# Layer-norm reciprocal root moved to a token-per-partition layout, with a diagonal extraction on VectorE and a spreading matmul back into PSUM

A Trainium2 kernel in raw Bass, reviewed for correctness before it was run.

## The reference

~~~python
import jax, jax.numpy as jnp
from jax import lax
import numpy as np
D_MODEL = 1024
BATCH = 1
SEQ = 256
DEPTH = 2
DEC_BATCH = 8
DEC_SEQ = 4
PAST_LEN = 2048
PAGE_SIZE = 128
D_MIX = D_MODEL
D_A = D_MIX // 4
D_B = D_MIX // 4
D_C = D_MIX // 4
D_D = D_MIX - D_A - D_B - D_C
CONV_A_W = 31
CONV_C_W = 3
CHUNK = 128
N_HEADS_B = 4
HD_B = D_B // N_HEADS_B
POOL_WINDOWS = (2, 4, 8, 16)
N_POOL_GROUPS = 4
POOL_GC = D_D // N_POOL_GROUPS
POOL_PAST = 15
D_IN = 2 * D_A + 2 * D_B + 3 * D_C + D_D
SPLIT_POINTS = (D_A, 2 * D_A, 2 * D_A + D_B, 2 * D_A + 2 * D_B, 2 * D_A + 2 * D_B + D_C,
                2 * D_A + 2 * D_B + 2 * D_C, 2 * D_A + 2 * D_B + 3 * D_C)
D_FF = (7 * D_MODEL) // 2
N_EXPERTS = 8
TOP_K = 2
MOE_BLOCK = 128
N_DENSE = (DEPTH + 1) // 2
N_MOE = DEPTH // 2
ALPHA = (2.0 * DEPTH) ** 0.25
BETA = (8.0 * DEPTH) ** -0.25
LN_EPS = 1e-5
kernel_name = "hymba_conv_gmlp_pool_deepnorm_decode"
def layer_norm(x, g, b):
    xf = x.astype(jnp.float32)
    mu = jnp.mean(xf, axis=-1, keepdims=True)
    var = jnp.mean(jnp.square(xf - mu), axis=-1, keepdims=True)
    return ((xf - mu) * lax.rsqrt(var + LN_EPS) * g + b).astype(x.dtype)
def causal_depthwise_conv(past, cur, w):
    width, ch = w.shape
    ext = jnp.concatenate([past, cur], axis=1)
    y = lax.conv_general_dilated(ext, w[:, None, :].astype(ext.dtype), window_strides=(1,),
                                 padding='VALID', dimension_numbers=('NWC', 'WIO', 'NWC'),
                                 feature_group_count=ch)
    return y, ext[:, ext.shape[1] - (width - 1):]
def chunk_gmlp(u, v, w_s, b_s):
    bsz, L, _ = v.shape
    n_chunks = -(-L // CHUNK)
    pad = n_chunks * CHUNK - L
    vp = jnp.pad(v, ((0, 0), (0, pad), (0, 0))).reshape(bsz, n_chunks, CHUNK, N_HEADS_B, HD_B)
    mask = jnp.tril(jnp.ones((CHUNK, CHUNK), dtype=bool))
    ws = jnp.where(mask[None], w_s, 0)
    s = jnp.einsum('hij,bcjhd->bcihd', ws, vp) + jnp.transpose(b_s)[None, None, :, :, None]
    s = s.reshape(bsz, n_chunks * CHUNK, D_B)[:, :L]
    return u * s
def pool_mixer(past, cur, w_pool, scale, start_pos):
    bsz, L, _ = cur.shape
    ext = jnp.concatenate([past, cur], axis=1)
    cs = jnp.pad(jnp.cumsum(ext.astype(jnp.float32), axis=1), ((0, 0), (1, 0), (0, 0)))
    end = cs[:, POOL_PAST + 1:]
    pos = (start_pos + jnp.arange(L)).astype(jnp.float32)
    means = []
    for g, w in enumerate(POOL_WINDOWS):
        sl = slice(g * POOL_GC, (g + 1) * POOL_GC)
        start = cs[:, POOL_PAST + 1 - w:POOL_PAST + 1 - w + L, sl]
        count = jnp.minimum(pos + 1.0, float(w))[None, :, None]
        means.append((end[..., sl] - start) / count)
    mean = jnp.concatenate(means, axis=-1)
    d = (mean - cur.astype(jnp.float32)).astype(cur.dtype).reshape(bsz, L, N_POOL_GROUPS, POOL_GC)
    y = jnp.einsum('blgc,gcd->blgd', d, w_pool).reshape(bsz, L, D_D) * scale
    return y, ext[:, ext.shape[1] - POOL_PAST:]
def dense_swiglu(h, w_gate, w_up, w_down):
    return (jax.nn.silu(h @ w_gate) * (h @ w_up)) @ w_down
def moe_swiglu(h, w_router, w_gate, w_up, w_down):
    T, D = h.shape
    logits = (h @ w_router).astype(jnp.float32)
    top_logit, top_e = lax.top_k(logits, TOP_K)
    gates = jax.nn.softmax(top_logit, axis=-1).astype(h.dtype)
    n_assign = T * TOP_K
    flat_e = top_e.reshape(-1)
    order = jnp.argsort(flat_e)
    sorted_e = flat_e[order]
    sorted_tok = (order // TOP_K).astype(jnp.int32)
    counts = jnp.bincount(flat_e, length=N_EXPERTS).astype(jnp.int32)
    padded = (counts + MOE_BLOCK - 1) // MOE_BLOCK * MOE_BLOCK
    pad_end = jnp.cumsum(padded)
    pad_start = pad_end - padded
    start = jnp.cumsum(counts) - counts
    dest = pad_start[sorted_e] + (jnp.arange(n_assign, dtype=jnp.int32) - start[sorted_e])
    cap = (-(-n_assign // MOE_BLOCK) + N_EXPERTS) * MOE_BLOCK
    n_blocks = cap // MOE_BLOCK
    slot_tok = jnp.full((cap,), T, dtype=jnp.int32).at[dest].set(sorted_tok)
    block_e = jnp.minimum(
        jnp.searchsorted(pad_end, jnp.arange(n_blocks, dtype=jnp.int32) * MOE_BLOCK, side='right'),
        N_EXPERTS - 1)
    h_pad = jnp.concatenate([h, jnp.zeros((1, D), h.dtype)], axis=0)
    def expert_block(args):
        tok, e = args
        xb = h_pad[tok]
        return (jax.nn.silu(xb @ w_gate[e]) * (xb @ w_up[e])) @ w_down[e]
    y_slots = lax.map(expert_block, (slot_tok.reshape(n_blocks, MOE_BLOCK), block_e))
    y_assign = y_slots.reshape(cap, D)[dest]
    w_assign = gates.reshape(-1)[order]
    return jnp.zeros((T, D), h.dtype).at[sorted_tok].add(y_assign * w_assign[:, None])
def trunk(x, past_a, past_c, past_d, start_pos, p):
    bsz, L, _ = x.shape
    h = layer_norm(x, p['ln_in_g'], p['ln_in_b'])
    end_pos = start_pos + L
    n_cur = end_pos - ((end_pos - 1) // CHUNK) * CHUNK
    outs_a, outs_c, outs_d, outs_v = [], [], [], []
    for i in range(DEPTH):
        z = h @ p['w_in'][i]
        a_val, a_gate, b_u, b_v, c_x, c_b, c_c, d_in = jnp.split(z, SPLIT_POINTS, axis=-1)
        a_glu = a_val * jax.nn.sigmoid(a_gate)
        a_conv, buf_a = causal_depthwise_conv(past_a[i], a_glu, p['conv_a_w'][i])
        y_a = jax.nn.silu(layer_norm(a_conv + p['conv_a_b'][i], p['ln_a_g'][i], p['ln_a_b'][i]))
        u = jax.nn.gelu(b_u, approximate=False)
        v = layer_norm(jax.nn.gelu(b_v, approximate=False), p['ln_v_g'][i], p['ln_v_b'][i])
        y_b = chunk_gmlp(u, v, p['w_s'][i], p['b_s'][i])
        c_conv, buf_c = causal_depthwise_conv(past_c[i], c_c * c_x, p['conv_c_w'][i])
        y_c = c_b * c_conv
        y_d, buf_d = pool_mixer(past_d[i], d_in, p['w_pool'][i], p['pool_scale'][i], start_pos)
        mix = jnp.concatenate([y_a, y_b, y_c, y_d], axis=-1) @ p['w_out'][i]
        h = layer_norm(ALPHA * h + mix, p['ln_mix_g'][i], p['ln_mix_b'][i])
        flat = h.reshape(bsz * L, D_MODEL)
        j = i // 2
        if i % 2 == 0:
            f = dense_swiglu(flat, p['w_ff_gate'][j], p['w_ff_up'][j], p['w_ff_down'][j])
        else:
            f = moe_swiglu(flat, p['w_router'][j], p['w_e_gate'][j], p['w_e_up'][j], p['w_e_down'][j])
        h = layer_norm(ALPHA * h + f.reshape(bsz, L, D_MODEL), p['ln_ffn_g'][i], p['ln_ffn_b'][i])
        outs_a.append(buf_a)
        outs_c.append(buf_c)
        outs_d.append(buf_d)
        outs_v.append(v[:, L - n_cur:])
    return h, jnp.stack(outs_a), jnp.stack(outs_c), jnp.stack(outs_d), jnp.stack(outs_v)
def setup_inputs(seed: int = 0) -> dict:
    key = jax.random.key(seed)
    ks = list(jax.random.split(key, 40))
    def nrm(idx, shape, scale):
        return jax.random.normal(ks[idx], shape, jnp.float32) * scale
    return {
        'x_prompt': nrm(0, (BATCH, SEQ, D_MODEL), 1.0),
        'x_sample': nrm(1, (DEC_BATCH, DEC_SEQ, D_MODEL), 1.0),
        'state_conv_a': nrm(2, (DEPTH, DEC_BATCH, CONV_A_W - 1, D_A), 0.5),
        'state_conv_c': nrm(3, (DEPTH, DEC_BATCH, CONV_C_W - 1, D_C), 1.0),
        'state_pool_d': nrm(4, (DEPTH, DEC_BATCH, POOL_PAST, D_D), 1.0),
        'ln_in_g': 1.0 + nrm(5, (D_MODEL,), 0.05),
        'ln_in_b': nrm(6, (D_MODEL,), 0.02),
        'w_in': nrm(7, (DEPTH, D_MODEL, D_IN), D_MODEL ** -0.5),
        'conv_a_w': nrm(8, (DEPTH, CONV_A_W, D_A), CONV_A_W ** -0.5),
        'conv_a_b': nrm(9, (DEPTH, D_A), 0.02),
        'ln_a_g': 1.0 + nrm(10, (DEPTH, D_A), 0.05),
        'ln_a_b': nrm(11, (DEPTH, D_A), 0.02),
        'ln_v_g': 1.0 + nrm(12, (DEPTH, D_B), 0.05),
        'ln_v_b': nrm(13, (DEPTH, D_B), 0.02),
        'w_s': nrm(14, (DEPTH, N_HEADS_B, CHUNK, CHUNK), CHUNK ** -0.5),
        'b_s': 1.0 + nrm(15, (DEPTH, N_HEADS_B, CHUNK), 0.05),
        'conv_c_w': nrm(16, (DEPTH, CONV_C_W, D_C), CONV_C_W ** -0.5),
        'w_pool': nrm(17, (DEPTH, N_POOL_GROUPS, POOL_GC, POOL_GC), POOL_GC ** -0.5),
        'pool_scale': 1.0 + nrm(18, (DEPTH, D_D), 0.05),
        'w_out': nrm(19, (DEPTH, D_MIX, D_MODEL), BETA * D_MIX ** -0.5),
        'ln_mix_g': 1.0 + nrm(20, (DEPTH, D_MODEL), 0.05),
        'ln_mix_b': nrm(21, (DEPTH, D_MODEL), 0.02),
        'w_ff_gate': nrm(22, (N_DENSE, D_MODEL, D_FF), D_MODEL ** -0.5),
        'w_ff_up': nrm(23, (N_DENSE, D_MODEL, D_FF), D_MODEL ** -0.5),
        'w_ff_down': nrm(24, (N_DENSE, D_FF, D_MODEL), BETA * D_FF ** -0.5),
        'w_router': nrm(25, (N_MOE, D_MODEL, N_EXPERTS), D_MODEL ** -0.5),
        'w_e_gate': nrm(26, (N_MOE, N_EXPERTS, D_MODEL, D_FF), D_MODEL ** -0.5),
        'w_e_up': nrm(27, (N_MOE, N_EXPERTS, D_MODEL, D_FF), D_MODEL ** -0.5),
        'w_e_down': nrm(28, (N_MOE, N_EXPERTS, D_FF, D_MODEL), BETA * D_FF ** -0.5),
        'ln_ffn_g': 1.0 + nrm(29, (DEPTH, D_MODEL), 0.05),
        'ln_ffn_b': nrm(30, (DEPTH, D_MODEL), 0.02),
    }
def reference(x_prompt, x_sample, state_conv_a, state_conv_c, state_pool_d,
              ln_in_g, ln_in_b, w_in, conv_a_w, conv_a_b, ln_a_g, ln_a_b, ln_v_g, ln_v_b,
              w_s, b_s, conv_c_w, w_pool, pool_scale, w_out, ln_mix_g, ln_mix_b,
              w_ff_gate, w_ff_up, w_ff_down, w_router, w_e_gate, w_e_up, w_e_down,
              ln_ffn_g, ln_ffn_b):
    p = dict(ln_in_g=ln_in_g, ln_in_b=ln_in_b, w_in=w_in, conv_a_w=conv_a_w, conv_a_b=conv_a_b,
             ln_a_g=ln_a_g, ln_a_b=ln_a_b, ln_v_g=ln_v_g, ln_v_b=ln_v_b, w_s=w_s, b_s=b_s,
             conv_c_w=conv_c_w, w_pool=w_pool, pool_scale=pool_scale, w_out=w_out,
             ln_mix_g=ln_mix_g, ln_mix_b=ln_mix_b, w_ff_gate=w_ff_gate, w_ff_up=w_ff_up,
             w_ff_down=w_ff_down, w_router=w_router, w_e_gate=w_e_gate, w_e_up=w_e_up,
             w_e_down=w_e_down, ln_ffn_g=ln_ffn_g, ln_ffn_b=ln_ffn_b)
    bsz = x_prompt.shape[0]
    dt = x_prompt.dtype
    zero_a = jnp.zeros((DEPTH, bsz, CONV_A_W - 1, D_A), dt)
    zero_c = jnp.zeros((DEPTH, bsz, CONV_C_W - 1, D_C), dt)
    zero_d = jnp.zeros((DEPTH, bsz, POOL_PAST, D_D), dt)
    y_prompt, conv_a_prompt, conv_c_prompt, pool_d_prompt, chunk_v_prompt = trunk(
        x_prompt, zero_a, zero_c, zero_d, 0, p)
    y_sample, conv_a_sample, conv_c_sample, pool_d_sample, chunk_v_sample = trunk(
        x_sample, state_conv_a, state_conv_c, state_pool_d, PAST_LEN, p)
    return (y_prompt, y_sample, conv_a_prompt, conv_c_prompt, pool_d_prompt, chunk_v_prompt,
            conv_a_sample, conv_c_sample, pool_d_sample, chunk_v_sample)
_drawn_inputs = setup_inputs
def setup_inputs(seed=0):
    import zlib
    import numpy as np
    out = dict(_drawn_inputs(seed))
    spreads = {}
    factors = {'conv_a_b': 3.331,
     'ln_a_g': 3.493,
     'ln_a_b': 15.333,
     'ln_v_b': 2.868,
     'b_s': 3.555,
     'pool_scale': 3.773}
    for name, (base, spread) in spreads.items():
        noise = np.random.default_rng([zlib.crc32(name.encode()), seed]).standard_normal(out[name].shape)
        drawn = base * np.exp(spread * noise) if base else spread * noise
        out[name] = __import__('jax').numpy.asarray(drawn.astype(out[name].dtype))
    for name, factor in factors.items():
        out[name] = (out[name] * factor).astype(out[name].dtype)
    return out
~~~

## The kernel before

This version passed the check below.

Parts that the change does not touch are left out, as marked.

~~~python
from contextlib import ExitStack
import numpy as np
import concourse.bass as bass
from concourse import mybir
ALU = mybir.AluOpType
ACT = mybir.ActivationFunctionType
AX_X = mybir.AxisListType.X
F32 = mybir.dt.float32
I32 = mybir.dt.int32
P = 128
DEPTH, D_MODEL, SEQ, DEC_BATCH, DEC_SEQ = 2, 1024, 256, 8, 4
N_SAMPLE = DEC_BATCH * DEC_SEQ
TOKENS = SEQ + N_SAMPLE
KB = D_MODEL // P
MB = 2
TAPS_A, TAPS_C, POOL_PAST = 31, 3, 15
PAST_A, PAST_C = TAPS_A - 1, TAPS_C - 1
HEADS, CHUNK = 4, 128
D_FF, N_EXPERTS = 3584, 8
FB = D_FF // P
ALPHA = (2.0 * DEPTH) ** 0.25
LN_EPS = 1e-5
TT = 3
TILE_ROWS = [P, P, TOKENS - 2 * P]
SLOTS = 7
FPC = 4
CH = KB * FPC * P
GROUPS = FB // FPC
CPI = 3 * GROUPS
assert CPI % SLOTS == 0
W = 104
MAX_EXTRA = 2 * TOKENS // (W + 1)
LEVELS = (TOKENS - 1) // W
CAND = LEVELS * N_EXPERTS
N_ITEMS = N_EXPERTS + MAX_EXTRA + 1
LEN_A = PAST_A + SEQ + DEC_BATCH * (PAST_A + DEC_SEQ)
LEN_C = PAST_C + SEQ + DEC_BATCH * (PAST_C + DEC_SEQ)
LEN_D = POOL_PAST + SEQ + DEC_BATCH * (POOL_PAST + DEC_SEQ)
VEC = [("conv_a_w", TAPS_A * MB), ("conv_a_b", MB), ("ln_a_g", MB), ("ln_a_b", MB), ("ln_v_g", MB),
       ("ln_v_b", MB), ("conv_c_w", TAPS_C * MB), ("pool_scale", MB), ("ln_mix_g", KB),
       ("ln_mix_b", KB), ("ln_ffn_g", KB), ("ln_ffn_b", KB)]
VEC_LAYER = sum(n for _, n in VEC)
VEC_ALL = 2 * KB + DEPTH * VEC_LAYER
CST = [("ident", P), ("before", P), ("inv_count", MB * TOKENS), ("slot", W), ("rank8", N_EXPERTS),
       ("valid", TT), ("extra_no", MAX_EXTRA), ("earlier", CAND * CAND), ("cand_expert", CAND),
       ("cand_level", CAND)]
CST_ALL = sum(n for _, n in CST)
Z_BLOCKS = [2, 3, 0, 1, 6, 7, 4, 5, 14, 15, 12, 13, 8, 9, 10, 11]
Z_CHUNKS = [0, 1, 3, 2]
Z_BY_ACT = [0, 1, 4, 5, 6, 7, 8, 9, 10, 11]
Z_BY_DVE = [2, 3, 12, 13, 14, 15]
LNS = ["in", "v0", "a0", "mix0", "ffn0", "v1", "a1", "mix1", "ffn1"]
LN_BLOCKS = {n: (MB if n[0] in "va" else KB) for n in LNS}
LN_AT = {n: sum(LN_BLOCKS[m] for m in LNS[:i]) for i, n in enumerate(LNS)}
def vec_at(name, layer=None):
    if layer is None:
        return {"ln_in_g": 0, "ln_in_b": KB}[name]
    at = 2 * KB + layer * VEC_LAYER
# ... lines 59 to 70 left out
def build(nc, t_in, t_out):
    ctx = ExitStack()
    with ctx:
        def sb(name, shape, dt=F32):
            return ctx.enter_context(nc.sbuf_tensor(name, shape, dt))
        def sem(name):
            return ctx.enter_context(nc.semaphore(name))
        ring = [sb(f"ring{i}", [P, CH]) for i in range(SLOTS)]
        h = sb("h", [P, KB, TOKENS])
        r = sb("r", [P, KB, TOKENS])
        ybuf = sb("ybuf", [P, KB * TOKENS])
        ext_a = sb("ext_a", [P, MB, LEN_A])
        ext_c = sb("ext_c", [P, MB, LEN_C])
        ext_d = sb("ext_d", [P, MB, LEN_D])
        work = sb("work", [P, FB * TOKENS])
        vec = sb("vec", [P, VEC_ALL])
        cst = sb("cst", [P, CST_ALL])
        ones = sb("ones", [P, P])
        ones_mix = sb("ones_mix", [P, P])
        ones_model = sb("ones_model", [P, P])
        ws_t = sb("ws_t", [P, DEPTH, HEADS, CHUNK])
        ws_s = sb("ws_s", [N_SAMPLE, DEPTH, HEADS, N_SAMPLE])
        bs = sb("bs", [P, DEPTH, MB, TOKENS])
        w_pool = sb("w_pool", [P, DEPTH, MB, P])
        w_router = sb("w_router", [P, KB, N_EXPERTS])
        var_eps = sb("var_eps", [P, TOKENS])
        rstd = sb("rstd", [P, TOKENS])
        minus_half = sb("minus_half", [P, TOKENS])
        table = sb("table", [1, 1 + MAX_EXTRA], I32)
        bank = [ctx.enter_context(nc.psum_tensor(f"bank{i}", [P, 512], F32)) for i in range(8)]
        def part(buf, at, *dims):
            n = int(np.prod(dims))
            v = buf[:, at:at + n]
            if len(dims) == 2:
                v = v.rearrange("p (a b) -> p a b", a=dims[0])
            if len(dims) == 3:
                v = v.rearrange("p (a b c) -> p a b c", a=dims[0], b=dims[1])
            return v, at + n
        at = 0
        acc_a, at = part(work, at, MB, TOKENS)
        sig, at = part(work, at, MB, TOKENS)
        gv, at = part(work, at, MB, TOKENS)
        vn, at = part(work, at, MB, TOKENS)
# ... lines 114 to 152 left out
        tab_f, at = part(ybuf, at, 1 + MAX_EXTRA)
        assert at <= KB * TOKENS
        def const(name, dims=None):
            a, n = cst_at(name)
            v = cst[:, a:a + n]
            return v.rearrange("p (a b) -> p a b", a=dims) if dims else v
        ident = const("ident")
        before = const("before")
        ring_in = [sem(f"ring_in{i}") for i in range(SLOTS)]
        x_in, vec_in, cst_in, par_in = sem("x_in"), sem("vec_in"), sem("cst_in"), sem("par_in")
        past_a, past_c, past_d = sem("past_a"), sem("past_c"), sem("past_d")
        ones_ready, setup = sem("ones_ready"), sem("setup")
        pool_set = sem("pool_set")
        ln_mean, ln_xc, ln_sq, ln_var = sem("ln_mean"), sem("ln_xc"), sem("ln_sq"), sem("ln_var")
        ln_ve, ln_rs, ln_xn, ln_out = sem("ln_ve"), sem("ln_rs"), sem("ln_xn"), sem("ln_out")
        z_ready, z_act, z_dve = sem("z_ready"), sem("z_act"), sem("z_dve")
        conv_a, conv_c, gated_c = sem("conv_a"), sem("conv_c"), sem("gated_c")
        v_turned, v_tok_dve, v_tok_act = sem("v_turned"), sem("v_tok_dve"), sem("v_tok_act")
        mixed_b, b_sum, y_b = sem("mixed_b"), sem("b_sum"), sem("y_b")
        pool_step, mapped_d, y_d = sem("pool_step"), sem("mapped_d"), sem("y_d")
        proj_ready, r_ready = sem("proj_ready"), sem("r_ready")
        gate_ready, up_ready, silu_done, act_done = (sem("gate_ready"), sem("up_ready"),
                                                     sem("silu_done"), sem("act_done"))
        down_chunk = sem("down_chunk")
        st_a, st_c, st_d, st_v, st_y = sem("st_a"), sem("st_c"), sem("st_d"), sem("st_v"), sem("st_y")
        logits_ready, h_turned, h_tok_dve, h_tok_act = (sem("logits_ready"), sem("h_turned"),
                                                        sem("h_tok_dve"), sem("h_tok_act"))
        route, exp_done, chosen_ready, pos_ready = (sem("route"), sem("exp_done"),
                                                    sem("chosen_ready"), sem("pos_ready"))
        table_ready, chosen_top = sem("table_ready"), sem("chosen_top")
        chunk_done = sem("chunk_done")
# ... lines 184 to 216 left out
        START = len(stream)
# ... lines 218 to 233 left out
        def _(sp):
# ... lines 235 to 243 left out
            def load_item(i, expert, first):
                for p, (kind, g) in enumerate(item_chunks):
# ... lines 246 to 258 left out
                    sp.dma_start(slot, src).then_inc(ring_in[c % SLOTS], 16)
            load_item(0, 0, True)
            with sp.Fori(1, N_EXPERTS) as i:
                load_item(i, i, False)
# ... lines 263 to 270 left out
            for half in range(2):
                sp.wait_ge(ln_out, LN_AT["ffn1"] + 4 * (half + 1))
                sp.dma_start(y_out[:, 4 * half:4 * half + 4, :], h[:, 4 * half:4 * half + 4, :]).then_inc(st_y, 16)
            sp.wait_ge(st_y, 32)
        @block.tensor
        def _(pe):
            mm = nc.tensor.matmul
            def ln_sums(name, x, sq, weights, ready):
                n, nb = LNS.index(name), LN_BLOCKS[name]
                for b in range(nb):
                    ready(b)
                    last = mm(bank[6][:, 0:TOKENS], weights[:, :], x[:, b, :], start=(b == 0), stop=(b == nb - 1))
                last.then_inc(ln_mean, 1)
                yield
                for b in range(nb):
                    pe.wait_ge(ln_sq, LN_AT[name] + b + 1)
                    last = mm(bank[7][:, 0:TOKENS], weights[:, :], sq[:, b, :], start=(b == 0), stop=(b == nb - 1))
                last.then_inc(ln_var, 1)
                yield
            def large_ln(name, ready):
                for _ in ln_sums(name, r if name != "in" else h, sq_l, ones_model, ready):
                    pass
            def z_block(layer, n, c0):
                if n % 4 == 0:
                    arrived(pe, c0 + n // 4)
                if n >= 6:
                    if n - 6 in Z_BY_ACT:
                        pe.wait_ge(z_act, len(Z_BY_ACT) * layer + Z_BY_ACT.index(n - 6) + 1)
                    else:
                        pe.wait_ge(z_dve, len(Z_BY_DVE) * layer + Z_BY_DVE.index(n - 6) + 1)
                at = Z_BLOCKS[n] % FPC * P
                for k in range(KB):
                    last = mm(bank[n % 6][:, 0:TOKENS], slot_of(c0 + n // 4)[:, k, at:at + P], h[:, k, :],
                              start=(k == 0), stop=(k == KB - 1))
                last.then_inc(z_ready, 1)
            def mixer(layer, c0):
                ln_in = "in" if layer == 0 else "ffn0"
                name_v, name_a = f"v{layer}", f"a{layer}"
                pe.wait_ge(ln_out, LN_AT[ln_in] + KB)
                ln_v = ln_sums(name_v, gv, sq_s, ones_mix,
                               lambda b: pe.wait_ge(z_act, 10 * layer + 3 + b))
                ln_a = ln_sums(name_a, acc_a, sq_s, ones_mix,
                               lambda b: pe.wait_ge(conv_a, 4 * TAPS_A * (layer + 1)))
                for n in range(10):
                    z_block(layer, n, c0)
                next(ln_v)
                for n in range(10, 12):
                    z_block(layer, n, c0)
                next(ln_v)
                z_block(layer, 12, c0)
                pe.wait_ge(ln_xc, LN_AT[name_v] + MB)
                next(ln_a)
                for n in range(13, 15):
                    z_block(layer, n, c0)
                pe.wait_ge(ln_ve, LNS.index(name_v) + 1)
                next(ln_a)
                z_block(layer, 15, c0)
                for b in range(MB):
                    pe.wait_ge(pool_step, 8 * (layer + 1))
                    pe.wait_ge(z_act, 10 * (layer + 1))
                    mm(bank[4 + b][:, 0:TOKENS], w_pool[:, layer, b, :], dd[:, b, :],
                       start=True, stop=True).then_inc(mapped_d, 1)
                pe.wait_ge(ln_out, LN_AT[name_v] + MB)
                pe.wait_ge(ln_xc, LN_AT[name_a] + MB)
                for t in range(2):
                    for b in range(MB):
                        last = nc.tensor.transpose(bank[6][:, t * 256 + b * P:t * 256 + (b + 1) * P],
                                                   vn[:, b, t * P:(t + 1) * P], ident)
                last.then_inc(v_turned, 1)
                pe.wait_ge(ln_ve, LNS.index(name_a) + 1)
                for b in range(MB):
                    last = nc.tensor.transpose(bank[7][0:N_SAMPLE, b * P:(b + 1) * P], vn[:, b, SEQ:TOKENS], ident)
                last.then_inc(v_turned, 1)
                pe.wait_ge(v_tok_dve, layer + 1)
                pe.wait_ge(v_tok_act, layer + 1)
                pe.wait_ge(z_dve, len(Z_BY_DVE) * layer + 4)
                for b in range(MB):
                    for half in range(2):
                        head, lo = 2 * b + half, 64 * half
                        for t in range(2):
                            mm(bank[b][lo:lo + 64, t * P:(t + 1) * P], v_tok[:, t, head * 64:head * 64 + 64],
                               ws_t[:, layer, head, :], start=True, stop=True)
                        last = mm(bank[b][lo:lo + 64, SEQ:TOKENS], v_tok[0:N_SAMPLE, 2, head * 64:head * 64 + 64],
                                  ws_s[:, layer, head, :], start=True, stop=True)
                    last.then_inc(mixed_b, 1)
                c1 = c0 + len(Z_CHUNKS)
                for d in range(KB):
# ... lines 358 to 360 left out
                    for j, k in enumerate([6, 7, 4, 5, 0, 1, 2, 3]):
# ... lines 362 to 365 left out
                        if d == 0 and k == 0:
                            pe.wait_ge(ln_out, LN_AT[name_a] + MB)
                        if d == 0 and k == 2:
                            pe.wait_ge(y_b, 2 * (layer + 1))
                        last = mm(bank[(6 + d) % 8][:, 0:TOKENS], slot_of(c1 + d // FPC)[:, k, at:at + P], y[:, k, :],
                                  start=(j == 0), stop=(j == KB - 1))
                    last.then_inc(proj_ready, 1)
                return c1 + 2
            def dense(c0):
                pe.wait_ge(ln_out, LN_AT["mix0"] + KB)
                for f in range(FB):
                    g = f // FPC
# ... lines 378 to 383 left out
                    for which, ready in ((0, gate_ready), (1, up_ready)):
                        for k in range(KB):
                            last = mm(bank[2 * (f % 3) + which][:, 0:TOKENS],
                                      slot_of(c0 + 2 * g + which)[:, k, at:at + P], h[:, k, :],
                                      start=(k == 0), stop=(k == KB - 1))
                        last.then_inc(ready, 1)
                c0 += 2 * GROUPS
                pe.wait_ge(act_done, FB)
                for f in range(FB):
                    g = f // FPC
                    if f % FPC == 0:
                        arrived(pe, c0 + g)
                    for d in range(KB):
                        last = mm(bank[(6 + d) % 8][:, 0:TOKENS], down_of(c0 + g)[:, f % FPC, d * P:(d + 1) * P],
                                  act_d[:, f, :], start=(f == 0), stop=(f == FB - 1), skip_group_check=True)
                        if f == FB - 1:
                            last.then_inc(proj_ready, 1)
                    if f % FPC == FPC - 1 and f < FB - 1:
                        last.then_inc(down_chunk, 1)
                return c0 + GROUPS
            pe.wait_ge(ones_ready, 1)
            pe.wait_ge(x_in, 32)
            large_ln("in", lambda b: None)
            pe.wait_ge(setup, 1)
            pe.wait_ge(par_in, PARAMS * 16)
            pe.wait_ge(cst_in, 16)
            c = mixer(0, 0)
            large_ln("mix0", lambda b: pe.wait_ge(r_ready, b + 1))
            c = dense(c)
            large_ln("ffn0", lambda b: pe.wait_ge(r_ready, KB + b + 1))
            c = mixer(1, c)
            large_ln("mix1", lambda b: pe.wait_ge(r_ready, 2 * KB + b + 1))
            pe.wait_ge(ln_out, LN_AT["mix1"] + KB)
            for t in range(TT):
                rows = TILE_ROWS[t]
                for k in range(KB):
                    last = mm(bank[0][0:rows, t * 8:t * 8 + 8], h[:, k, t * P:t * P + rows], w_router[:, k, :],
                              start=(k == 0), stop=(k == KB - 1))
            last.then_inc(logits_ready, 1)
            for t in range(TT):
                rows = TILE_ROWS[t]
                for half in range(2):
                    for k in range(4):
                        last = nc.tensor.transpose(bank[2 + 2 * t + half][0:rows, k * P:(k + 1) * P],
                                                   h[:, 4 * half + k, t * P:t * P + rows], ident)
                    last.then_inc(h_turned, 1)
            pe.wait_ge(chosen_ready, 1)
            for t in range(TT):
                for s in range(t + 1):
                    mm(bank[1][:, t * 8:t * 8 + 8], (before if s == t else ones)[:, :], chosen[:, s, :],
                       start=(s == 0), stop=(s == t))
            for s in range(TT):
                last = mm(bank[1][:, 24:32], ones[:, :], chosen[:, s, :], start=(s == 0), stop=(s == TT - 1))
            last.then_inc(pos_ready, 1)
            def gather(n):
                pe.wait_ge(sel_ready, n + 1)
                for k in range(KB):
                    for t in range(TT):
                        rows = TILE_ROWS[t]
                        last = mm(bank[6 + k // 4][:, k % 4 * W:(k % 4 + 1) * W],
                                  h_tok[0:rows, t, k * P:(k + 1) * P], sel[0:rows, t, :],
                                  start=(t == 0), stop=(t == TT - 1))
                last.then_inc(gathered, 1)
# ... lines 447 to 451 left out
            with pe.Fori(0, n_items) as i:
# ... lines 453 to 499 left out
                for d in range(KB):
# ... lines 501 to 506 left out
                    mm(bank[d % 4][:, 0:TOKENS], y_tok[0:W, d * P:(d + 1) * P], scat[0:W, :],
                       start=True, stop=True).then_inc(scattered, 1)
            pe.wait_ge(added, n_items * KB + KB)
            large_ln("ffn1", lambda b: None)
        @block.scalar
        def _(act):
            A = nc.scalar.activation
# ... lines 514 to 516 left out
            def ln_squares(name, x, sq):
                for b in range(LN_BLOCKS[name]):
                    act.wait_ge(ln_xc, LN_AT[name] + b + 1)
                    A(sq[:, b, :], x[:, b, :], ACT.Square).then_inc(ln_sq, 1)
            def ln_gain(name, x, out, g, bias, func=ACT.Identity):
                for b in range(LN_BLOCKS[name]):
                    act.wait_ge(ln_xn, LN_AT[name] + b + 1)
                    A(out[:, b, :], x[:, b, :], func, scale=vec[:, g + b:g + b + 1],
                      bias=vec[:, bias + b:bias + b + 1]).then_inc(ln_out, 1)
# ... lines 526 to 534 left out
            def mixer(layer):
# ... lines 536 to 552 left out
                for b in range(MB):
                    act.wait_ge(mapped_d, 2 * layer + b + 1)
                    A(y[:, 6 + b, :], bank[4 + b][:, 0:TOKENS], ACT.Copy,
                      scale=v_at("pool_scale", layer, b)).then_inc(y_d, 1)
                ln_gain(f"a{layer}", acc_a, y, vec_at("ln_a_g", layer), vec_at("ln_a_b", layer), ACT.Silu)
                act.wait_ge(v_turned, 2 * layer + 2)
# ... lines 559 to 576 left out
            for t in range(TT):
                rows = TILE_ROWS[t]
                act.wait_ge(h_turned, 2 * t + 2)
                A(h_tok[0:rows, t, 512:1024], bank[3 + 2 * t][0:rows, :], ACT.Copy).then_inc(h_tok_act, 1)
            act.wait_ge(route, 5)
            A(col[:, 2, :], col[:, 2, :], ACT.Exp).then_inc(exp_done, 1)
# ... lines 583 to 602 left out
                A(y_tok[0:W, 512:1024], bank[5][0:W, :], ACT.Copy).then_inc(yt_act, 1)
            large_ln("ffn1", vec_at("ln_ffn_g", 1), vec_at("ln_ffn_b", 1))
        @block.vector
        def _(dve):
            V = nc.vector
            def v_at(name, layer, b):
                a = vec_at(name, layer) + b
                return vec[:, a:a + 1]
            def ln_centre(name, x):
                dve.wait_ge(ln_mean, LNS.index(name) + 1)
                for b in range(LN_BLOCKS[name]):
                    V.tensor_tensor(x[:, b, :], x[:, b, :], bank[6][:, 0:TOKENS], ALU.subtract).then_inc(ln_xc, 1)
            def ln_scale(name, x):
                n = LNS.index(name)
                dve.wait_ge(ln_var, n + 1)
                V.tensor_scalar(var_eps[:, :], bank[7][:, 0:TOKENS], LN_EPS, None, ALU.add).then_inc(ln_ve, 1)
                dve.wait_ge(ln_rs, n + 1)
                for b in range(LN_BLOCKS[name]):
                    V.tensor_tensor(x[:, b, :], x[:, b, :], rstd[:, :], ALU.mult).then_inc(ln_xn, 1)
            def residual(use):
                for d in range(KB):
                    dve.wait_ge(proj_ready, KB * use + d + 1)
                    V.scalar_tensor_tensor(out=r[:, d, :], in0=h[:, d, :], scalar=ALPHA,
                                           in1=bank[(6 + d) % 8][:, 0:TOKENS], op0=ALU.mult,
                                           op1=ALU.add).then_inc(r_ready, 1)
            def mixer(layer):
                dve.wait_ge(past_a, 64 * (layer + 1))
                if layer:
                    dve.wait_ge(st_a, 64)
                for b in range(MB):
                    n = 2 + b
                    dve.wait_ge(z_ready, 16 * layer + n + 1)
                    dve.wait_ge(z_act, 10 * layer + b + 1)
                    V.tensor_tensor(prompt_of(ext_a, b, PAST_A), bank[n % 6][:, 0:SEQ], sig[:, b, 0:SEQ], ALU.mult)
                    V.tensor_tensor(samples_of(ext_a, b, PAST_A, PAST_A, PAST_A + DEC_SEQ),
                                    sample_cols(bank[n % 6]), sample_cols(sig[:, b, :]),
                                    ALU.mult).then_inc(z_dve, 1)
                dve.wait_ge(z_dve, 6 * layer + 2)
                steps = 4 * TAPS_A * layer
                for tap in range(TAPS_A):
                    for b in range(MB):
                        w = v_at("conv_a_w", layer, tap * MB + b)
                        for src, out in ((ext_a[:, b, tap:tap + SEQ], acc_a[:, b, 0:SEQ]),
                                         (samples_of(ext_a, b, PAST_A, tap, tap + DEC_SEQ), sample_cols(acc_a[:, b, :]))):
                            if tap == 0:
                                V.tensor_scalar(out, src, w, v_at("conv_a_b", layer, b), ALU.mult,
                                                ALU.add).then_inc(conv_a, 1)
                            else:
                                dve.wait_ge(conv_a, steps - 3)
                                V.scalar_tensor_tensor(out=out, in0=src, scalar=w, in1=out, op0=ALU.mult,
                                                       op1=ALU.add).then_inc(conv_a, 1)
                            steps += 1
                ln_centre(f"v{layer}", gv)
# ... lines 656 to 659 left out
                for b in range(MB):
                    n = 12 + b
                    dve.wait_ge(z_ready, 16 * layer + n + 1)
                    dve.wait_ge(z_act, 10 * layer + 9 + b)
                    V.tensor_tensor(prompt_of(ext_c, b, PAST_C), bank[n % 6][:, 0:SEQ], cc[:, b, 0:SEQ], ALU.mult)
                    V.tensor_tensor(samples_of(ext_c, b, PAST_C, PAST_C, PAST_C + DEC_SEQ),
                                    sample_cols(bank[n % 6]), sample_cols(cc[:, b, :]),
                                    ALU.mult).then_inc(z_dve, 1)
                ln_centre(f"a{layer}", acc_a)
                n_out = LEN_C - PAST_C
                for tap in range(TAPS_C):
                    for b in range(MB):
                        w = v_at("conv_c_w", layer, tap * MB + b)
                        src, out = ext_c[:, b, tap:tap + n_out], acc_c[:, b, 0:n_out]
                        if tap == 0:
                            dve.wait_ge(z_dve, 6 * layer + 3 + b)
                            V.tensor_scalar(out, src, w, None, ALU.mult).then_inc(conv_c, 1)
                        else:
                            dve.wait_ge(conv_c, 6 * layer + 2 * (tap - 1) + b + 1)
                            V.scalar_tensor_tensor(out=out, in0=src, scalar=w, in1=out, op0=ALU.mult,
                                                   op1=ALU.add).then_inc(conv_c, 1)
                ln_scale(f"a{layer}", acc_a)
                for b in range(MB):
                    n = 14 + b
                    dve.wait_ge(z_ready, 16 * layer + n + 1)
                    dve.wait_ge(conv_c, 6 * layer + 5 + b)
                    V.tensor_tensor(y[:, 4 + b, 0:SEQ], bank[n % 6][:, 0:SEQ], acc_c[:, b, 0:SEQ], ALU.mult)
                    rows = acc_c[:, b, SEQ + PAST_C:LEN_C].rearrange("p (s l) -> p s l", s=DEC_BATCH)[:, :, 0:DEC_SEQ]
                    V.tensor_tensor(sample_cols(y[:, 4 + b, :]), sample_cols(bank[n % 6]), rows,
                                    ALU.mult).then_inc(z_dve, 1)
                dve.wait_ge(v_turned, 2 * layer + 1)
                V.tensor_copy(v_tok[:, 0:2, :], bank[6][:, :].rearrange("p (t n) -> p t n", t=2)).then_inc(v_tok_dve, 1)
                for b in range(MB):
                    dve.wait_ge(mixed_b, 2 * layer + b + 1)
                    V.tensor_tensor(cc[:, b, :], bank[b][:, 0:TOKENS], bs[:, layer, b, :], ALU.add).then_inc(b_sum, 1)
                    dve.wait_ge(b_sum, 2 * layer + b + 1)
                    V.tensor_tensor(y[:, 2 + b, :], cc[:, b, :], gu[:, b, :], ALU.mult).then_inc(y_b, 1)
            V.memset(ones_model[:, :], 1.0 / D_MODEL)
            V.memset(minus_half[:, :], -0.5)
            V.memset(ones_mix[:, :], 1.0 / (MB * P))
            V.memset(ones[:, :], 1.0).then_inc(ones_ready, 1)
            V.memset(ext_a[:, :, 0:PAST_A], 0.0)
            V.memset(ext_c[:, :, 0:PAST_C], 0.0)
            V.memset(ext_d[:, :, 0:POOL_PAST], 0.0)
            V.memset(sum_a[:, :, 0:1], 0.0).then_inc(ones_ready, 1)
            ln_centre("in", h)
            ln_scale("in", h)
            dve.wait_ge(par_in, PARAMS * 16)
            mixer(0)
            residual(0)
            ln_centre("mix0", r)
            ln_scale("mix0", r)
            dve.wait_ge(st_v, 64)
            for f in range(FB):
                dve.wait_ge(silu_done, f + 1)
                dve.wait_ge(up_ready, f + 1)
                V.tensor_tensor(act_d[:, f, :], gate_d[:, f % 2, :], bank[2 * (f % 3) + 1][:, 0:TOKENS],
                                ALU.mult).then_inc(act_done, 1)
            residual(1)
            ln_centre("ffn0", r)
            ln_scale("ffn0", r)
            mixer(1)
# ... lines 722 to 729 left out
            def over_experts(v):
                return v.unsqueeze(2).broadcast_to([P, TT, N_EXPERTS])
            rank8 = const("rank8").unsqueeze(1).broadcast_to([P, TT, N_EXPERTS])
            dve.wait_ge(ln_out, LN_AT["mix1"] + KB)
            dve.wait_ge(st_v, 128)
            step(V.memset(logit[:, :, :], 0.0))
# ... lines 736 to 740 left out
            def top(values, hot, best):
# ... lines 742 to 744 left out
                for ins in (
                    lambda: V.tensor_tensor(key[:, :, :], values, over_experts(best), ALU.is_equal),
                    lambda: V.tensor_tensor(key[:, :, :], key[:, :, :], rank8, ALU.mult),
                    lambda: V.tensor_reduce(col[:, 7, :], key[:, :, :], AX_X, ALU.max),
                    lambda: V.tensor_tensor(hot, key[:, :, :], over_experts(col[:, 7, :]), ALU.is_equal),
# ... lines 750 to 759 left out
            valid = over_experts(const("valid"))
            V.tensor_tensor(chosen[:, :, :], chosen[:, :, :], valid, ALU.mult).then_inc(chosen_ready, 1)
            for t in range(TT):
                dve.wait_ge(h_turned, 2 * t + 1)
                rows = TILE_ROWS[t]
                V.tensor_copy(h_tok[0:rows, t, 0:512], bank[2 + 2 * t][0:rows, :]).then_inc(h_tok_dve, 1)
            step(V.tensor_tensor(col[:, 2, :], col[:, 1, :], col[:, 0, :], ALU.subtract))
            dve.wait_ge(pos_ready, 1)
# ... lines 768 to 815 left out
            for d in range(KB):
                V.tensor_scalar(r[:, d, :], h[:, d, :], ALPHA, None, ALU.mult).then_inc(added, 1)
            dve.wait_ge(table_ready, 1)
            dve.wait_ge(gathered, 1)
            V.tensor_copy(xg[:, 0:4, :], bank[6][:, 0:4 * W].rearrange("p (k n) -> p k n", k=4)).then_inc(xg_dve, 1)
            n_items = dve.value_load(table[0:1, 0:1], min_val=N_EXPERTS, max_val=N_EXPERTS + MAX_EXTRA)
            with dve.Fori(0, n_items) as i:
# ... lines 823 to 829 left out
                for g in range(GROUPS):
# ... lines 831 to 834 left out
                    V.tensor_tensor(act_e[:, g % 2, :], gate_e[:, g % 2, :], bank[2 * (g % 2) + 1][:, 0:FPC * W],
                                    ALU.mult).then_inc(e_act, 1)
                    if g == 3:
                        select(sel, bass.ds(i + 1, 1), sel_ready)
# ... lines 839 to 844 left out
                for d in range(KB):
                    dve.wait_ge(scattered, i * KB + d + 1)
                    V.tensor_tensor(r[:, d, :], r[:, d, :], bank[d % 4][:, 0:TOKENS], ALU.add).then_inc(added, 1)
            ln_centre("ffn1", r)
            ln_scale("ffn1", r)
        @block.gpsimd
        def _(pool):
            G = nc.gpsimd
            G.dma_start(vec[:, :], t_in["vec"]).then_inc(vec_in, 16)
            G.dma_start(cst[:, :], t_in["cst"]).then_inc(cst_in, 16)
            G.memset(w_pool[:, :, :, :], 0.0).then_inc(pool_set, 1)
            for layer in range(DEPTH):
# ... lines 857 to 876 left out
            pool.wait_ge(par_in, PARAMS * 16)
            for layer in range(DEPTH):
                G.affine_select(out=ws_t[:, layer, :, :], in_=ws_t[:, layer, :, :], compare_op=ALU.is_ge, fill=0.0,
                                base=0, pattern=[[0, HEADS], [1, CHUNK]], channel_multiplier=-1)
            w4 = ws_s[:, :, :, :].rearrange("p l h i -> p (l h) i")
            G.affine_select(out=w4, in_=w4, compare_op=ALU.is_ge, fill=0.0, base=0,
                            pattern=[[0, DEPTH * HEADS], [1, N_SAMPLE]], channel_multiplier=-1).then_inc(pool_set, 1)
            pool.wait_ge(pool_set, 2)
            w5 = ws_s[:, :, :, :].rearrange("p l h (s i) -> p (l h) s i", s=DEC_BATCH)
            G.affine_select(out=w5, in_=w5, compare_op=ALU.is_ge, fill=0.0, base=0,
                            pattern=[[0, DEPTH * HEADS], [-DEC_SEQ, DEC_BATCH], [0, DEC_SEQ]],
                            channel_multiplier=1).then_inc(setup, 1)
            def layer_norm_root(name):
                n = LNS.index(name)
                pool.wait_ge(ln_ve, n + 1)
                G.tensor_tensor(rstd[:, :], var_eps[:, :], minus_half[:, :], ALU.pow).then_inc(ln_rs, 1)
            def pooling(layer):
                base = 8 * layer
                pool.wait_ge(past_d, 64 * (layer + 1))
                pool.wait_ge(z_act, 10 * layer + 8)
                n = LEN_D
                def add(dst, src, p0, b0, shift, lo):
                    return G.tensor_tensor(dst[p0:P, b0:MB, lo:n], src[p0:P, b0:MB, lo:n],
                                           src[p0:P, b0:MB, lo - shift:n - shift], ALU.add)
                add(sum_a, ext_d, 0, 0, 1, 1).then_inc(pool_step, 1)
                pool.wait_ge(pool_step, base + 1)
                add(sum_b, sum_a, 0, 0, 2, 3).then_inc(pool_step, 1)
                pool.wait_ge(pool_step, base + 2)
                add(sum_a, sum_b, 0, 1, 4, 7).then_inc(pool_step, 1)
                pool.wait_ge(pool_step, base + 3)
                add(sum_b, sum_a, 64, 1, 8, 15).then_inc(pool_step, 1)
                pool.wait_ge(pool_step, base + 4)
                inv = const("inv_count", MB)
                for lo, s in ((0, sum_a), (64, sum_b)):
                    hi = lo + 64
                    G.tensor_tensor(dd[lo:hi, :, 0:SEQ], s[lo:hi, :, POOL_PAST:POOL_PAST + SEQ],
                                    inv[lo:hi, :, 0:SEQ], ALU.mult)
                    for b in range(MB):
                        last = G.tensor_tensor(sample_cols(dd[:, b, :])[lo:hi],
                                               samples_of(s, b, POOL_PAST, POOL_PAST, POOL_PAST + DEC_SEQ)[lo:hi],
                                               sample_cols(inv[:, b, :])[lo:hi], ALU.mult)
                    last.then_inc(pool_step, 1)
                pool.wait_ge(pool_step, base + 6)
# ... lines 920 to 930 left out
            layer_norm_root("in")
            pool.wait_ge(cst_in, 16)
            pool.wait_ge(ones_ready, 2)
            for layer in range(DEPTH):
# ... lines 935 to 941 left out
                store_rows(layer, ext_c, PAST_C, "conv_c", st_c)
                pool.wait_ge(ln_out, LN_AT[f"v{layer}"] + MB)
                for b in range(MB):
                    G.dma_start(t_out["v_p"][layer, b * P:(b + 1) * P], vn[:, b, SEQ - CHUNK:SEQ]).then_inc(st_v, 16)
# ... lines 946 to 955 left out
PARAMS = 3 * DEPTH + 1 + 2 * DEPTH
_OUTS = {"y_t": (D_MODEL, TOKENS), "conv_a_p": (DEPTH, MB * P, PAST_A), "conv_a_s": (DEPTH, MB * P, DEC_BATCH, PAST_A),
# ... lines 958 to 960 left out
def constants():
# ... lines 962 to 967 left out
    c["slot"] = np.tile(np.arange(W), (P, 1))
    c["rank8"] = np.tile(N_EXPERTS - np.arange(N_EXPERTS), (P, 1))
    c["valid"] = np.stack([np.arange(P) < n for n in TILE_ROWS], 1)
    c["extra_no"] = np.tile(np.arange(MAX_EXTRA), (P, 1))
    c["earlier"] = np.tile(np.tril(np.ones((CAND, CAND)), -1).reshape(-1), (P, 1))
    c["cand_expert"] = np.tile(np.arange(CAND) % N_EXPERTS, (P, 1))
    c["cand_level"] = np.tile(np.arange(CAND) // N_EXPERTS, (P, 1))
    return np.concatenate([c[n].reshape(P, size) for n, size in CST], axis=1).astype(np.float32)
def kernel(**inputs):
# ... lines 977 to 989 left out
    arrays["ws_s"] = np.tile(x["w_s"][:, :, :DEC_SEQ, :DEC_SEQ].transpose(0, 1, 3, 2), (1, 1, DEC_BATCH, DEC_BATCH))
    bias = np.concatenate([x["b_s"], x["b_s"], np.tile(x["b_s"][:, :, :DEC_SEQ], (1, 1, DEC_BATCH))], axis=2)
# ... lines 992 to 996 left out
    t_in = {k[3:]: nc.dram_tensor(k, v.shape, F32, kind="ExternalInput").ap() for k, v in arrays.items()}
    t_out = {k: nc.dram_tensor(f"out_{k}", s, F32, kind="ExternalOutput").ap() for k, s in _OUTS.items()}
# ... lines 999 to 1012 left out
~~~

## The change

The GpSimd power over a [128, 288] tile, whose 128 rows are all the same, sits on the critical path of every layer norm. The change takes the diagonal of the broadcast variance in bank 7 with a fused multiply-and-reduce on VectorE, so that each token's variance plus epsilon sits once in `var_tok` [128, 3]. GpSimd then raises only 384 values to the power -0.5. TensorE spreads the result back over all partitions by multiplying a broadcast column of `rstd_tok` with the identity, and VectorE scales from bank 7.

~~~diff
--- before.py
+++ after.py
@@ -92,11 +92,12 @@
         ws_s = sb("ws_s", [N_SAMPLE, DEPTH, HEADS, N_SAMPLE])
         bs = sb("bs", [P, DEPTH, MB, TOKENS])
         w_pool = sb("w_pool", [P, DEPTH, MB, P])
         w_router = sb("w_router", [P, KB, N_EXPERTS])
-        var_eps = sb("var_eps", [P, TOKENS])
-        rstd = sb("rstd", [P, TOKENS])
-        minus_half = sb("minus_half", [P, TOKENS])
+        diag = sb("diag", [P, P])
+        var_tok = sb("var_tok", [P, TT])
+        rstd_tok = sb("rstd_tok", [P, TT])
+        minus_half = sb("minus_half", [P, TT])
         table = sb("table", [1, 1 + MAX_EXTRA], I32)
         bank = [ctx.enter_context(nc.psum_tensor(f"bank{i}", [P, 512], F32)) for i in range(8)]
         def part(buf, at, *dims):
             n = int(np.prod(dims))
@@ -164,8 +165,9 @@
         ones_ready, setup = sem("ones_ready"), sem("setup")
         pool_set = sem("pool_set")
         ln_mean, ln_xc, ln_sq, ln_var = sem("ln_mean"), sem("ln_xc"), sem("ln_sq"), sem("ln_var")
         ln_ve, ln_rs, ln_xn, ln_out = sem("ln_ve"), sem("ln_rs"), sem("ln_xn"), sem("ln_out")
+        ln_spread = sem("ln_spread")
         z_ready, z_act, z_dve = sem("z_ready"), sem("z_act"), sem("z_dve")
         conv_a, conv_c, gated_c = sem("conv_a"), sem("conv_c"), sem("gated_c")
         v_turned, v_tok_dve, v_tok_act = sem("v_turned"), sem("v_tok_dve"), sem("v_tok_act")
         mixed_b, b_sum, y_b = sem("mixed_b"), sem("b_sum"), sem("y_b")
@@ -286,8 +288,15 @@
                     pe.wait_ge(ln_sq, LN_AT[name] + b + 1)
                     last = mm(bank[7][:, 0:TOKENS], weights[:, :], sq[:, b, :], start=(b == 0), stop=(b == nb - 1))
                 last.then_inc(ln_var, 1)
                 yield
+                pe.wait_ge(ln_rs, n + 1)
+                for t in range(TT):
+                    rows = TILE_ROWS[t]
+                    last = mm(bank[7][:, t * P:t * P + rows], rstd_tok[0:rows, t:t + 1].broadcast_to([rows, P]),
+                              ident[0:rows, 0:rows], start=True, stop=True)
+                last.then_inc(ln_spread, 1)
+                yield
             def large_ln(name, ready):
                 for _ in ln_sums(name, r if name != "in" else h, sq_l, ones_model, ready):
                     pass
             def z_block(layer, n, c0):
@@ -317,15 +326,17 @@
                 for n in range(10, 12):
                     z_block(layer, n, c0)
                 next(ln_v)
                 z_block(layer, 12, c0)
+                next(ln_v)
                 pe.wait_ge(ln_xc, LN_AT[name_v] + MB)
                 next(ln_a)
                 for n in range(13, 15):
                     z_block(layer, n, c0)
-                pe.wait_ge(ln_ve, LNS.index(name_v) + 1)
+                pe.wait_ge(ln_xn, LN_AT[name_v] + MB)
                 next(ln_a)
                 z_block(layer, 15, c0)
+                next(ln_a)
                 for b in range(MB):
                     pe.wait_ge(pool_step, 8 * (layer + 1))
                     pe.wait_ge(z_act, 10 * (layer + 1))
                     mm(bank[4 + b][:, 0:TOKENS], w_pool[:, layer, b, :], dd[:, b, :],
@@ -336,9 +347,9 @@
                     for b in range(MB):
                         last = nc.tensor.transpose(bank[6][:, t * 256 + b * P:t * 256 + (b + 1) * P],
                                                    vn[:, b, t * P:(t + 1) * P], ident)
                 last.then_inc(v_turned, 1)
-                pe.wait_ge(ln_ve, LNS.index(name_a) + 1)
+                pe.wait_ge(ln_xn, LN_AT[name_a] + MB)
                 for b in range(MB):
                     last = nc.tensor.transpose(bank[7][0:N_SAMPLE, b * P:(b + 1) * P], vn[:, b, SEQ:TOKENS], ident)
                 last.then_inc(v_turned, 1)
                 pe.wait_ge(v_tok_dve, layer + 1)
@@ -402,8 +413,9 @@
                         last.then_inc(down_chunk, 1)
                 return c0 + GROUPS
             pe.wait_ge(ones_ready, 1)
             pe.wait_ge(x_in, 32)
+            pe.wait_ge(cst_in, 16)
             large_ln("in", lambda b: None)
             pe.wait_ge(setup, 1)
             pe.wait_ge(par_in, PARAMS * 16)
             pe.wait_ge(cst_in, 16)
@@ -614,12 +626,17 @@
                     V.tensor_tensor(x[:, b, :], x[:, b, :], bank[6][:, 0:TOKENS], ALU.subtract).then_inc(ln_xc, 1)
             def ln_scale(name, x):
                 n = LNS.index(name)
                 dve.wait_ge(ln_var, n + 1)
-                V.tensor_scalar(var_eps[:, :], bank[7][:, 0:TOKENS], LN_EPS, None, ALU.add).then_inc(ln_ve, 1)
-                dve.wait_ge(ln_rs, n + 1)
+                for t in range(TT):
+                    rows = TILE_ROWS[t]
+                    last = V.tensor_tensor_reduce(out=diag[0:rows, 0:rows], in0=bank[7][0:rows, t * P:t * P + rows],
+                                                  in1=ident[0:rows, 0:rows], scale=1.0, scalar=LN_EPS, op0=ALU.mult,
+                                                  op1=ALU.add, accum_out=var_tok[0:rows, t:t + 1])
+                last.then_inc(ln_ve, 1)
+                dve.wait_ge(ln_spread, n + 1)
                 for b in range(LN_BLOCKS[name]):
-                    V.tensor_tensor(x[:, b, :], x[:, b, :], rstd[:, :], ALU.mult).then_inc(ln_xn, 1)
+                    V.tensor_tensor(x[:, b, :], x[:, b, :], bank[7][:, 0:TOKENS], ALU.mult).then_inc(ln_xn, 1)
             def residual(use):
                 for d in range(KB):
                     dve.wait_ge(proj_ready, KB * use + d + 1)
                     V.scalar_tensor_tensor(out=r[:, d, :], in0=h[:, d, :], scalar=ALPHA,
@@ -695,15 +712,17 @@
                     dve.wait_ge(b_sum, 2 * layer + b + 1)
                     V.tensor_tensor(y[:, 2 + b, :], cc[:, b, :], gu[:, b, :], ALU.mult).then_inc(y_b, 1)
             V.memset(ones_model[:, :], 1.0 / D_MODEL)
             V.memset(minus_half[:, :], -0.5)
+            V.memset(var_tok[:, :], 1.0)
             V.memset(ones_mix[:, :], 1.0 / (MB * P))
             V.memset(ones[:, :], 1.0).then_inc(ones_ready, 1)
             V.memset(ext_a[:, :, 0:PAST_A], 0.0)
             V.memset(ext_c[:, :, 0:PAST_C], 0.0)
             V.memset(ext_d[:, :, 0:POOL_PAST], 0.0)
             V.memset(sum_a[:, :, 0:1], 0.0).then_inc(ones_ready, 1)
             ln_centre("in", h)
+            dve.wait_ge(cst_in, 16)
             ln_scale("in", h)
             dve.wait_ge(par_in, PARAMS * 16)
             mixer(0)
             residual(0)
@@ -888,9 +907,9 @@
                             channel_multiplier=1).then_inc(setup, 1)
             def layer_norm_root(name):
                 n = LNS.index(name)
                 pool.wait_ge(ln_ve, n + 1)
-                G.tensor_tensor(rstd[:, :], var_eps[:, :], minus_half[:, :], ALU.pow).then_inc(ln_rs, 1)
+                G.tensor_tensor(rstd_tok[:, :], var_tok[:, :], minus_half[:, :], ALU.pow).then_inc(ln_rs, 1)
             def pooling(layer):
                 base = 8 * layer
                 pool.wait_ge(past_d, 64 * (layer + 1))
                 pool.wait_ge(z_act, 10 * layer + 8)
~~~

## The check

The check is the build for the chip, then a run in the instruction-level simulator with its race detector on. The run must end, and the outputs must be finite and agree with the reference within bounds. The ways it can end:

A. it passes
B. a data race: two accesses to the same memory (SBUF, PSUM or DRAM) that nothing orders, a PSUM bank conflict among them
C. a semaphore race: a wait that different increments can meet, or an increment or clear that is not ordered with a wait and can change what the wait sees
D. deadlock or hang: instructions wait on each other for ever, whether the build finds the cycle, the simulator stops, or the run times out
E. NaN or inf turns up in an output or on the way
F. wrong values: finite, but they differ from the reference by more than the check allows
G. a read of memory that was never written or still holds another tile's data, or an access out of bounds
H. the build refuses the kernel: no space, an operand or instruction that the hardware rules do not allow, or a check of the builder such as low-precision accumulation
I. the chip stops the program with an error

## The review, before the run

**Arithmetic and layout.** After the variance matmul every row of bank 7 holds var[n], so `bank[7][0:rows, t * P:t * P + rows]` times `ident` leaves var[t*128+p] in row p. Starting the sum at `LN_EPS` gives var + eps, if `scalar` is the initial value of the reduction. The spread computes sum over k of rstd[k]·I[k,n] = rstd[n] on all 128 output rows. Shapes agree: lhsT [rows,128], rhs [rows,rows], out [128,rows], with rows 128, 128, 32. Only one VectorE input is in PSUM.

**Uninitialised reads.** GpSimd reads all of `var_tok`. Rows 32..127 of column 2 come from `V.memset(var_tok[:, :], 1.0)`, which `ones_ready` covers. `ident` is guarded by the new `cst_in` waits on both engines.

**Bank 7.** The diagonal reads end at `ln_ve`, and the spread follows through `ln_rs`. The multiplies follow `ln_spread`.
- In the mixer, the variance of `a` waits `ln_xn >= LN_AT[name_v] + MB` (10 in layer 0, 30 in layer 1).
- The bank 7 transposes wait `ln_xn >= LN_AT[name_a] + MB`.
- After the large norms the next user waits for all of `ln_out`, which follows `ln_xn`.

Each spread matmul has its own start. A later start clears written bits but leaves earlier columns' data. The `mixed_b` matmuls already do this safely.

**Counts.** `ln_spread`, `ln_rs` and `ln_ve` each rise once per norm in the order of `LNS`. Both generators reach their third yield, and `large_ln` exhausts its generator.

**Deadlock.** TensorE now waits for `ln_rs` of v after z block 12. VectorE's root input needs only `ln_var`, already issued. Its blocks 12 and 13 come after `ln_scale(v)`, so nothing visible on that path needs z block 13. For `a`, TensorE waits after z block 15. VectorE needs block 13 and the mean of `a`, both earlier, while blocks 14 and 15 are consumed after `ln_scale(a)`. ScalarE's `mapped_d` work comes after the squares. No visible cycle.

**Reuse of the small tiles across norms.** VectorE passes `ln_spread` before the next norm, which implies that GpSimd's read of `var_tok` and TensorE's read of `rstd_tok` are done. Both are safe.

**Least trusted: `diag`.** Three consecutive `V.tensor_tensor_reduce` calls write `diag[0:rows, 0:rows]`:
- t=0 writes the full 128×128.
- t=1 writes the same 128×128.
- t=2 writes 32×32 inside it.

Only the last carries `last.then_inc(ln_ve, 1)`, and no wait stands between them. These are overlapping writes on one engine that no semaphore orders.

The kernel does not rely on program order alone for overlapping VectorE accesses elsewhere. The taps wait `conv_a, steps - 3`. The `cc` product waits `b_sum`. Even the zeroing of `logit` goes through `step(...)`. The Trainium skill's page "VectorE: DVE Perf Modes" says that the drain between VectorE instructions does not make a same-engine dependency safe without a semaphore. It shows this for reads after writes.

The values in `diag` are never read, so the numbers survive. A detector that asks for completion before the next conflicting access would still report the first layer norm. If it accepts write-after-write on an in-order engine, nothing else here stops the run. A `diag` slice per tile, or a wait between the three, would close the doubt.

**Smaller doubts.** The multiply-and-reduce may meet a build rule. If `scalar` were added per element, eps would grow up to 128-fold. The zero-step stationary operand has 128 fp32 columns and looks legal. SBUF use shrinks.

Chances: A 0.40, B 0.46, C 0.01, D 0.03, E 0.01, F 0.03, G 0.01, H 0.04, I 0.01.

Forecast: B

## The result

The version failed with a data race.

~~~text
RaceCondition: Single-core race (core 0)
WRITE(diag) without proper synchronization with prior op WRITE(diag) which is DVE instruction #18, but this WRITE is only synchronized with DVE instructions through #17.
Prior Instruction I-3269 : DVE TENSOR_TENSOR_REDUCE wait:S[ln_var]>=1 out=[dt.float32@diag_set:[[128, 128], [1, 128]], dt.float32@var_tok_set:[[3, 128], [1, 1]]] in=[dt.float32@bank7_set:[[512, 128], [1, 128]], dt.float32@cst_set:[[1240, 128], [1, 128]], 0.00001, 1] isa_opcode=174 verify=True op_name=TENSOR_TENSOR_REDUCE rd1_en=True subdim=0 shape=CustomDveShape.TTSS imm2=0.0 row=1 perf_max=0 stateful=False 
Current Instruction I-3270 : DVE TENSOR_TENSOR_REDUCE out=[dt.float32@diag_set:[[128, 128], [1, 128]], dt.float32@var_tok_set+1:[[3, 128], [1, 1]]] in=[dt.float32@bank7_set+128:[[512, 128], [1, 128]], dt.float32@cst_set:[[1240, 128], [1, 128]], 0.00001, 1] isa_opcode=174 verify=True op_name=TENSOR_TENSOR_REDUCE rd1_en=True subdim=0 shape=CustomDveShape.TTSS imm2=0.0 row=1 perf_max=0 stateful=False 
~~~

## The repair

A later version passed the same check. Against the failing version:

~~~diff
--- before.py
+++ after.py
@@ -87,19 +87,19 @@
         cst = sb("cst", [P, CST_ALL])
         ones = sb("ones", [P, P])
         ones_mix = sb("ones_mix", [P, P])
         ones_model = sb("ones_model", [P, P])
         ws_t = sb("ws_t", [P, DEPTH, HEADS, CHUNK])
         ws_s = sb("ws_s", [N_SAMPLE, DEPTH, HEADS, N_SAMPLE])
         bs = sb("bs", [P, DEPTH, MB, TOKENS])
         w_pool = sb("w_pool", [P, DEPTH, MB, P])
         w_router = sb("w_router", [P, KB, N_EXPERTS])
-        diag = sb("diag", [P, P])
+        diag = sb("diag", [P, TT, P])
         var_tok = sb("var_tok", [P, TT])
         rstd_tok = sb("rstd_tok", [P, TT])
         minus_half = sb("minus_half", [P, TT])
         table = sb("table", [1, 1 + MAX_EXTRA], I32)
         bank = [ctx.enter_context(nc.psum_tensor(f"bank{i}", [P, 512], F32)) for i in range(8)]
         def part(buf, at, *dims):
             n = int(np.prod(dims))
             v = buf[:, at:at + n]
             if len(dims) == 2:
@@ -623,19 +623,19 @@
             def ln_centre(name, x):
                 dve.wait_ge(ln_mean, LNS.index(name) + 1)
                 for b in range(LN_BLOCKS[name]):
                     V.tensor_tensor(x[:, b, :], x[:, b, :], bank[6][:, 0:TOKENS], ALU.subtract).then_inc(ln_xc, 1)
             def ln_scale(name, x):
                 n = LNS.index(name)
                 dve.wait_ge(ln_var, n + 1)
                 for t in range(TT):
                     rows = TILE_ROWS[t]
-                    last = V.tensor_tensor_reduce(out=diag[0:rows, 0:rows], in0=bank[7][0:rows, t * P:t * P + rows],
+                    last = V.tensor_tensor_reduce(out=diag[0:rows, t, 0:rows], in0=bank[7][0:rows, t * P:t * P + rows],
                                                   in1=ident[0:rows, 0:rows], scale=1.0, scalar=LN_EPS, op0=ALU.mult,
                                                   op1=ALU.add, accum_out=var_tok[0:rows, t:t + 1])
                 last.then_inc(ln_ve, 1)
                 dve.wait_ge(ln_spread, n + 1)
                 for b in range(LN_BLOCKS[name]):
                     V.tensor_tensor(x[:, b, :], x[:, b, :], bank[7][:, 0:TOKENS], ALU.mult).then_inc(ln_xn, 1)
             def residual(use):
                 for d in range(KB):
                     dve.wait_ge(proj_ready, KB * use + d + 1)
~~~

## Which parts matter

Each of these was run through the same check:

- only the part of the repair at lines 96 to 96 (from `diag = sb("diag", [P, P])`) of the failing version: was refused by the build ("IndexError: slice (Some(0), Some(128), None) for dimension 1 is out of range [0, 3] for [128, 3, 128] /   line 1018, in kernel: build(nc, t_in, t_out) /   line 617, in build: @block.vector")
- only the part of the repair at lines 632 to 632 (from `last = V.tensor_tensor_reduce(out=diag[0:rows, 0:rows], in0=bank[7][0:`) of the failing version: was refused by the build ("IndexError: too many indices for AP: access pattern is 2-dimensional, but 3 were indexed /   line 1018, in kernel: build(nc, t_in, t_out) /   line 617, in build: @block.vector")

## Why

**Where it is.** In `ln_scale`, the loop `for t in range(TT)` issues three `V.tensor_tensor_reduce` instructions. All three have `out=diag[0:rows, 0:rows]`, although only `accum_out=var_tok[0:rows, t:t + 1]` is wanted. With `TILE_ROWS` of 128, 128 and 32, trips 0 and 1 write the same 128×128 region and trip 2 writes its 32×32 corner. No wait stands inside the loop, and only the last instruction carries `.then_inc(ln_ve, 1)`.

**How the message comes about.** The prior instruction has `wait:S[ln_var]>=1`. That is the first layer norm, since `LNS.index("in") + 1` is 1. It reads `bank7_set` at offset 0 and accumulates into `var_tok_set` at offset 0, so it is trip t=0. The current instruction reads `bank7_set+128`, accumulates into `var_tok_set+1` and carries no wait, so it is trip t=1.

The instruction number can be counted out. The vector block first issues nine memsets, from `ones_model` to `sum_a`. The subtractions of `ln_centre("in", h)` then make eight more, 17 in all. The first reduce is therefore #18.

Its `dve.wait_ge(ln_var, n + 1)` closes a chain: VectorE's `ln_xc`, ScalarE's `ln_sq`, TensorE's `ln_var`. That chain proves completion up to #17 and no further. Trip 1 adds no newer proof, so its write to `diag` is "only synchronized with DVE instructions through #17" while #18 wrote the same bytes. By the same reading trip 2 would overlap trip 1. The printed message does not show that.

**The repair.** It declares `diag = sb("diag", [P, TT, P])` and writes `out=diag[0:rows, t, 0:rows]`. Each trip now has its own 128-column slice, so no two writes within one norm overlap and none needs ordering.

Reuse in the next norm is already ordered. `ln_ve` is raised by the third reduce, GpSimd waits for it and raises `ln_rs`, TensorE waits for that and raises `ln_spread`, and VectorE waits for `ln_spread` before its multiplies. The passing run accepts this chain, so for this detector the increment on the third reduce covers the two before it.

This removes the overlap itself. It was an overlap of unwanted results only: the change introduces `diag` and shows no reader of it, so no value depended on the order.

**The partial runs.** Either line alone is refused with an IndexError: with the declaration alone the slice `0:rows` is out of range for dimension 1 of [128, 3, 128], and with the slice alone there are too many indices for a 2-dimensional access pattern. The two lines form one indivisible repair. These runs show nothing about the race beyond that.

**What has nothing to do with it.** The repair leaves the spreading matmuls, the `ln_xn` and `ln_rs` waits, the `var_tok` memset, the `cst_in` waits and the smaller GpSimd power as they were. The later version passed with them, so the layout and numerics of the new path were good enough for the check.

A wait between the three reduces, each raising a semaphore, should also order the writes. That was not run. The evidence also does not settle how much the three unordered writes really overlap in time.

## On a chip

Probably only the checker objects: the change shows no reader of `diag`, so no output could depend on which write lands last, and the `var_tok` columns are distinct. This rests on the code; the Trainium skill's page "VectorE: DVE Perf Modes" measures unordered reads after writes on one engine, and nothing shown measures a write after a write.

## The review in hindsight

The forecast and the cause were both right. The deciding step was to list what each trip writes to `diag` and then note: "Only the last carries `last.then_inc(ln_ve, 1)`, and no wait stands between them." It treated an output that nobody reads as a write like any other, and it predicted the first layer norm as the place.

The remaining doubt was the sentence "If it accepts write-after-write on an in-order engine, nothing else here stops the run", which left A at 0.40. Two of the three precedents cited, the `conv_a` taps and the `cc` product, involve a read of the earlier result. The third, the zeroing of `logit`, is followed by lines left out, so what its `step(...)` guards cannot be seen. They do not by themselves prove that a pure write after write is rejected, so some doubt was fair.

The review could have gone one step further and counted the proof. Nine memsets and eight subtractions put the first reduce at #18, and the `ln_var` wait reaches back only to #17.

Its smaller worries about a build refusal and the broadcast stationary operand are closed by the later version, which passed with the stationary operand unchanged and only the `out` of the multiply-and-reduce changed. The worry about a per-element epsilon is answered only as far as the check's bounds, which are not printed, would show it.

## What to carry to other kernels

An output that is thrown away is still a write: when a fused reduce needs an elementwise destination, check that destination for overlap between consecutive instructions as carefully as the result. A single increment on the last instruction of a loop may serve later waiters, as the check accepted here for VectorE, but it does not order the trips against each other. Where the trips share a scratch region, consider giving each its own slice, as the passing version did, and check that the next reuse of the slices is ordered too. Program order on one engine did not satisfy this race detector, even for two writes that nobody reads.
